# A change to a kernel

A Trainium2 kernel in raw Bass. Each change is traced through the code before it is run; then its result is given, and at the end why.

## The inputs

From the reference program:

~~~python
D_MODEL = 1024
BATCH = 1
SEQ = 256
DEPTH = 1
MEM_LEN = 256
DIFF_HEADS = 4
DIFF_HEAD_DIM = 64
DIFF_WIDTH = DIFF_HEADS * 2 * DIFF_HEAD_DIM
MOBA_HEADS = 8
MOBA_HEAD_DIM = 64
MOBA_WIDTH = MOBA_HEADS * MOBA_HEAD_DIM
MIX_WIDTH = DIFF_WIDTH + MOBA_WIDTH
MOBA_BLOCK = 256
MOBA_TOPK = 3
Q_BLOCK = 128
ROPE_THETA = 500000.0
ROT_DIM = 64 // 4
MEM_HEADS = 4
MEM_HEAD_DIM = D_MODEL // MEM_HEADS
N_EXPERTS = 32
TOP_K = 4
D_FF = D_MODEL
SWIGLU_ALPHA = 1.702
SWIGLU_LIMIT = 7.0
LN_EPS = 1e-5
RMS_EPS = 1e-5
DEEPNORM_ALPHA = (2.0 * DEPTH) ** 0.25
DEEPNORM_BETA = (8.0 * DEPTH) ** -0.25
kernel_name = "hybrid_diffattn_moba_memxattn_moe_deepnorm"
~~~

The reference program's inputs, by name, type and shape:

~~~text
x: float32 [1, 256, 1024]
mem: float32 [1, 256, 1024]
w_in: float32 [1, 1024, 3072]
diff_lambda_q1: float32 [1, 64]
diff_lambda_k1: float32 [1, 64]
diff_lambda_q2: float32 [1, 64]
diff_lambda_k2: float32 [1, 64]
diff_subln_g: float32 [1, 128]
w_mix_out: float32 [1, 1024, 1024]
ln1_g: float32 [1, 1024]
ln1_b: float32 [1, 1024]
mem_ln_g: float32 [1024]
mem_ln_b: float32 [1024]
w_mem_q: float32 [1, 1024, 1024]
w_mem_kv: float32 [1, 1024, 2048]
w_mem_o: float32 [1, 1024, 1024]
ln2_g: float32 [1, 1024]
ln2_b: float32 [1, 1024]
w_router: float32 [1, 1024, 32]
b_router: float32 [1, 32]
w_mlp1: float32 [1, 32, 1024, 2048]
b_mlp1: float32 [1, 32, 2048]
w_mlp2: float32 [1, 32, 1024, 1024]
b_mlp2: float32 [1, 32, 1024]
ln3_g: float32 [1, 1024]
ln3_b: float32 [1, 1024]
~~~

## The kernel

This version passes the check below. Parts that the changes do not touch are left out, as marked.

~~~python
from contextlib import ExitStack
import math
import numpy as np
import concourse.bass as bass
from concourse import mybir
F32 = mybir.dt.float32
F32R = mybir.dt.float32r
BF16 = mybir.dt.bfloat16
I32 = mybir.dt.int32
ALU = mybir.AluOpType
ACT = mybir.ActivationFunctionType
AX = mybir.AxisListType
ds = bass.ds
P = 128
D = 1024
S = 256
NT = S // P
KC = D // P
HD = 64
# ... lines 20 to 26 left out
E = 32
TOPK = 4
SLOTS = 64
# ... lines 30 to 46 left out
C_ID, C_IOTA, C_HOT, C_MASK, C_COS, C_SIN, C_TRI = 0, 128, 192, 225, 609, 625, 641
# ... lines 48 to 50 left out
def shape_constants():
# ... lines 52 to 58 left out
    c[:, C_IOTA:C_IOTA + SLOTS] = np.arange(SLOTS) + 1
    c[:, C_HOT:C_HOT + E + 1] = (row % E) == (np.arange(E + 1) % E)
    inv = (np.float32(500000.0) ** (-np.arange(0, 2 * ROT, 2, dtype=np.float32) / np.float32(2 * ROT))).astype(np.float32)
    ang = np.arange(S, dtype=np.float32)[:, None] * inv[None, :]
    for t in range(NT):
        c[:, C_COS + ROT * t:C_COS + ROT * (t + 1)] = np.cos(ang[P * t:P * (t + 1)])
        c[:, C_SIN + ROT * t:C_SIN + ROT * (t + 1)] = np.sin(ang[P * t:P * (t + 1)])
    return c
def plan_banks():
    plan, used, by_age = {}, [0] * 8, list(range(8))
    def take(names, allowed=range(8)):
        for name in names:
            b = next(b for b in by_age if b in allowed)
            by_age.remove(b)
            by_age.append(b)
            plan[name] = (b, used[b])
            used[b] += 1
    def tiles(*name):
        return [name + (t,) for t in range(NT)]
    def without(names):
# ... lines 79 to 86 stand in the diff
    free = without(tiles("vm", 1))
    take([("S", 14), ("S", 15), ("oT", 0, 0), ("oT", 1, 0)] + [("TA", j) for j in range(4, 8)], free)
    take(tiles("mix", 0), free)
    take([("PVT", 0), ("PVT", 1)], without(tiles("vm", 1) + tiles("mix", 0)))
    free = without(tiles("mix", 0))
    take([("TA", j) for j in range(8, 12)] + [("PVT", 2), ("PVT", 3)] + tiles("mix", 1), free)
    for name in tiles("mix", 0) + tiles("mix", 1):
        by_age.remove(plan[name][0])
        by_age.append(plan[name][0])
    take([("kmT", 0, j) for j in range(4)])
    take([("h1T", t, q) for t in range(NT) for q in range(2)])
    take([("kmT", 1, j) for j in range(4)])
    take([("qmT", 0, j) for j in range(4)] + [("MS", 0), ("MS", 1)])
    take([("qmT", 1, j) for j in range(4)] + [("TP", 0), ("TP", 1), ("MS", 2), ("MS", 3)])
    take([("PM", 0), ("TP", 2), ("PM", 1), ("TP", 3), ("PM", 2), ("PM", 3)])
    take(tiles("mo", 0))
    take(tiles("mo", 1), range(4, 8))
    for name, b in ((("rT", 0, 0), 0), (("rT", 1, 0), 1), (("rT", 0, 1), 2), (("rT", 1, 1), 3), (("lg", 0), 0), (("lg", 1), 1),
                    (("rank", 0), 2), (("rank", 1), 2)):
        take([name], [b])
    for b, (t, g) in enumerate((t, g) for t in range(NT) for g in range(2)):
        plan[("Y", t, g)] = (4 + b, used[4 + b])
    return plan, used
def decoder_layer(nc, a):
# ... lines 111 to 113 left out
    with ExitStack() as ctx:
        def sb(name, shape, dt=F32):
            return ctx.enter_context(nc.sbuf_tensor(name, shape, dt))
        def sem(name):
            return ctx.enter_context(nc.semaphore(name))
        banks = [ctx.enter_context(nc.psum_tensor(f"bank{i}", [P, 512], F32)) for i in range(8)]
        live = sb("live", [P, 6144])
        live_at = nc.sbuf_base - 4 * 6144
        scores = live[:, 0:2 * GROUP * SEG].rearrange("p (a b c) -> p a b c", a=2, b=GROUP)
        x_cols = live[:, 0:KC * S].rearrange("p (c n) -> p c n", c=KC)
        kmT = live[:, 0:KC * S].rearrange("p (c n) -> p c n", c=KC)
        qmT = live[:, KC * S:2 * KC * S].rearrange("p (c n) -> p c n", c=KC)
        pm = live[:, 4096:6144].rearrange("p (h t n) -> p h t n", h=MEM_HEADS, t=NT)
        rT = live[:, 0:2048].rearrange("p (c n) -> p c n", c=KC)
        late_tables = live[:, 2048:2048 + (KC + 2) * E].rearrange("p (c e) -> p c e", c=KC + 2)
        router_g, folded = late_tables[:, 0:KC, :], late_tables[:, KC:KC + 2, :]
        ranks_late = nc.alloc_sbuf_tensor_at("ranks_late", [P, 2, P], BF16, offset=live_at + 4 * (2048 + (KC + 2) * E))
        tri_b, ones_b = ranks_late[:, 0, :], ranks_late[:, 1, :]
        lg = live[:, 2560:2560 + NT * E].rearrange("p (t e) -> p t e", t=NT)
        best = live[:, 2624:2624 + NT * 8].rearrange("p (t e) -> p t e", t=NT)
        route = live[:, 2640:2640 + 4 * NT * E].rearrange("p (a t e) -> p a t e", a=4, t=NT)
        mask_b = live[:, 2896:2896 + NT * E // 2].bitcast(BF16).rearrange("p (t e) -> p t e", t=NT)
        h2 = live[:, 4096:6144].rearrange("p (t n) -> p t n", t=NT)
        h_parts = live[:, 0:3072].bitcast(BF16).rearrange("p (t j n) -> p t j n", t=NT, j=3)
        x_e = live[:, 3072:3584].rearrange("p (c n) -> p c n", c=KC)
# ... lines 139 to 144 stand in the diff
        bias_parts, b2 = bias_home[0:96, :], bias_home[96:P, :].bitcast(F32)
        pick = sb("pick", [P, NT, SLOTS], BF16)
        ident_b = sb("ident_b", [P, P], BF16)
        hot = sb("hot", [96, SLOTS], BF16)
        const = sb("const", [P, C_KEPT])
        pos = sb("pos", [P, NT, E + 1])
        wt = sb("wt", [P, NT, E])
        stats = sb("stats", [P, 2, 2, 6])
        mv_ln = sb("mv_ln", [P, 8, 2])
        ln_s = sb("ln_s", [P, 8, 2])
        half = sb("half", [P, 8])
        small = sb("small", [P, 16])
        sweeps_i = sb("sweeps_i", [P, 2], I32)
        lam = sb("lam", [P, 8])
        top_max = sb("top_max", [P, 4, 2, GROUP])
        sums = sb("sums", [P, 4, 2, GROUP])
        recips = sb("recips", [P, 4, 2, GROUP])
        rms = sb("rms", [P, 3, 8])
        mem_s = sb("mem_s", [P, 4, MEM_HEADS, 2])
        ident = const[:, C_ID:C_ID + P]
        iota = const[:, C_IOTA:C_IOTA + SLOTS]
# ... lines 166 to 178 left out
        left = at_place("left", [P, 2, KC, S], F32R, 12)
        left_o = left
# ... lines 181 to 204 left out
        cols2 = in_place("cols2", [P, 2, KC], F32, 5)
        router_sums = in_place("router_sums", [P, 2, E], F32, 5)
        ranks_early = in_place("ranks_early", [P, 2, P], BF16, 23)
        tri = in_place("tri", [P, P], F32, 23)
        tables_early = in_place("tables_early", [P, KC + 2, E], F32, 23)
        b_router = in_place("b_router", [P, E], F32, 23)
        wtT = at_place("turned_weights", [P, S], F32, PLACE[0])[96:P, :]
        mask = trig[:, 0:SEG]
        filled = [sem(f"bank_filled{i}") for i in range(8)]
        drained = [sem(f"bank_drained{i}") for i in range(8)]
        x_in, h_in = [sem(f"x_in{i}") for i in range(UNITS)], sem("h_in")
        first_in, first_high, first_low, x_low = sem("first_in"), sem("first_high"), sem("first_low"), sem("x_low")
        mem_in = [sem(f"mem_in{t}") for t in range(NT)]
        ident_in, const_in, tri_in = sem("ident_in"), sem("const_in"), sem("tri_in")
        gb_in, last_gb_in = sem("gb_in"), sem("last_gb_in")
        small_in, bias_in, router_in, b2_in = sem("small_in"), sem("bias_in"), sem("router_in"), sem("b2_in")
        unit_in = [sem(f"unit_in{i}") for i in range(RAW)]
        high_ready, low_ready = sem("high_ready"), sem("low_ready")
        unit_used = sem("unit_used")
# ... lines 224 to 230 stand in the diff
        var_ready, rstd_ready, ln_ready = sem("var_ready"), sem("rstd_ready"), sem("ln_ready")
        lam_sums, lam_exp = sem("lam_sums"), sem("lam_exp")
        roped, max_ready, exp_ready, mixed = sem("roped"), sem("max_ready"), sem("exp_ready"), sem("mixed")
        squared, rms_var, rms_rstd = sem("squared"), sem("rms_var"), sem("rms_rstd")
        o_ready = sem("o_ready")
        mem_max, pm_ready = sem("mem_max"), sem("pm_ready")
        best_ready, route_exp, mask_ready = sem("best_ready"), sem("route_exp"), sem("mask_ready")
        part_ready = [sem(f"part_ready{t}") for t in range(NT)]
        rest_ready = [sem(f"rest_ready{t}") for t in range(NT)]
        sweeps_ready = sem("sweeps_ready")
        piece_in = [sem(f"piece_in{i}") for i in range(NSLOT)]
        up_used, down_used, half_in = sem("up_used"), sem("down_used"), sem("half_in")
        hot_ready, hot_used = sem("hot_ready"), sem("hot_used")
        pick_ready, pick_w_ready = sem("pick_ready"), sem("pick_w_ready")
        gathered, x_e_ready = sem("gathered"), sem("x_e_ready")
        up_done, up_read = sem("up_done"), sem("up_read")
        glu_ready, sig_ready, act_ready, hid_ready = sem("glu_ready"), sem("sig_ready"), sem("act_ready"), sem("hid_ready")
        turned, back_ready = sem("turned"), sem("back_ready")
        hid_turned, hidT_ready = sem("hid_turned"), sem("hidT_ready")
# ... lines 250 to 253 left out
        def bank_for(pe, *name):
            b, n = plan[name]
            if n:
                pe.wait_ge(drained[b], n)
            return banks[b]
# ... lines 259 to 262 left out
        def wait_filled(eng, *name):
            b, n = plan[name]
            eng.wait_ge(filled[b], n + 1)
            return banks[b]
# ... lines 267 to 269 left out
        last_job = [("dq", 1), ("dk", 1), ("dv", 1), ("mq", 1), ("mk", 1), ("mv", 1), ("vm", 0, 1), ("vm", 1, 1),
# ... lines 271 to 286 left out
        def take_part(eng, part, t):
            eng.tensor_tensor(h2[:, t, :], h2[:, t, :], h_parts[:, t, part, :], ALU.subtract).then_inc(rest_ready[t], 1)
        block = ctx.enter_context(nc.Block())
        @block.sync
        def _(sp):
# ... lines 292 to 324 left out
            def free_slot(at):
# ... lines 326 to 349 left out
                elif at == 10:
                    wait_unit_used(sp, 63)
                    sp.wait_ge(ln_ready, 12)
# ... lines 353 to 372 left out
            for u in range(RAW, UNITS * len(BLOCKS)):
# ... lines 374 to 382 left out
                if u == 33:
                    sp.wait_ge(ln_ready, 4)
# ... lines 385 to 389 left out
                if u == 56:
                    sp.wait_ge(ln_ready, 8)
# ... lines 392 to 403 left out
            sweeps = sp.value_load(sweeps_i[0:1, 0:1], min_val=1, max_val=S // SLOTS)
            more = sp.value_load(sweeps_i[0:1, 1:2], min_val=0, max_val=S // SLOTS - 1)
# ... lines 406 to 417 left out
            for i, landed in enumerate((half_in, piece_in[NSLOT - 1])):
                half_piece = slice(2 * D * i, 2 * D * (i + 1))
# ... lines 420 to 423 left out
            for t in range(NT):
                for q in range(2):
                    sp.wait_ge(ln_ready, 12 + 2 * t + q + 1)
# ... lines 427 to 447 left out
        def _(pe):
            def turn_rows(name, src, t, q):
                b = bank_for(pe, name, t, q)
                for j in range(4):
                    c = 4 * q + j
                    last = pe.transpose(b[:, P * j:P * (j + 1)], src[:, t, P * c:P * (c + 1)], ident)
# ... lines 454 to 466 left out
            def project_rows(blk, act_, names, before=None, by_tile=False, between=None, chunks=range(KC)):
                b = [bank_for(pe, *names[t]) for t in range(NT)]
                for tiles in ([[0], [1]] if by_tile else [[0, 1]]):
                    for c in chunks:
                        u = UNITS * blk + c // 2
                        if tiles[0] == 0:
                            if c % 2 == 0 and u:
                                pe.wait_ge(low_ready, u + 1)
                            if before:
                                before(c)
                        if tiles[0] and between:
                            between(c)
                        for t in tiles:
                            mm = three_passes(b[t][:, :], [act_[:, part, c, P * t:P * (t + 1)] for part in range(2)],
                                              weights(u, c, slice(0, 512)), c == 0, c == KC - 1)
                            if c == KC - 1:
                                mm.then_inc(filled_by(*names[t]), 1)
                        if c % 2 and c < KC - 1 and tiles[-1] == NT - 1:
                            mm.then_inc(unit_used, 1)
            def project_cols(blk, act_, name, cb, before=None):
                b = [bank_for(pe, name, cb, j) for j in range(4)]
                for c in range(KC):
# ... lines 489 to 493 left out
                    for j in range(4):
                        mm = three_passes(b[j][:, 0:S], weights(u, c, slice(P * j, P * (j + 1))),
                                          [act_[:, part, c, :] for part in range(2)], c == 0, c == KC - 1)
                        if c == KC - 1:
                            mm.then_inc(filled_by(name, cb, j), 1)
                    if c % 2 and c < KC - 1:
                        mm.then_inc(unit_used, 1)
            def turn_heads(kind, index):
                pe.wait_ge(roped, index + 1)
                for t in range(NT):
                    b = bank_for(pe, "T" + kind, t)
                    for j in range(4):
                        last = pe.transpose(b[:, P * j:P * (j + 1)], qk_raw[:, t, index % 2, P * j:P * (j + 1)], ident)
                    last.then_inc(filled_by("T" + kind, t), 1)
            def score_pair(m):
                b = [bank_for(pe, "S", m + i) for i in range(2)]
                rows = [slice(HD * i, HD * (i + 1)) for i in range(2)]
                j = m % 8 // 2
                for i in range(2):
                    pe.matmul(b[i][:, P:SEG], qT[rows[i], j, P:S], kT[rows[i], j, :], start=True, stop=True)
                for i in range(2):
                    pe.matmul(b[i][:, 0:P], qT[rows[i], j, 0:P], kT[rows[i], j, 0:P], start=True, stop=True)\
                        .then_inc(filled_by("S", m + i), 1)
            def probs_at(j):
                return (j // 2, 2 * (j % 2)) if j < 4 else (2 + (j - 4) // 4, (j - 4) % 4)
            def turn_probs(j):
                g, i = probs_at(j)
                pe.wait_ge(mixed, g + 1)
                b = bank_for(pe, "TA", j)
                for n in range(3):
                    last = pe.transpose(b[:, P * n:P * (n + 1)], scores[:, g % 2, i, P * n:P * (n + 1)], ident)
                last.then_inc(filled_by("TA", j), 1)
            def weigh(j):
                wait_drained(pe, "TA", j)
                b = bank_for(pe, "PV", j)
# ... lines 529 to 533 left out
            def weigh_pair(p):
                b = bank_for(pe, "PVT", p)
# ... lines 536 to 538 left out
                for key, n, probs in ((0, 0, 0), (0, 1, 1), (1, 1, 2)):
                    for i, hd in enumerate(heads):
                        mm = pe.matmul(b[HD * i:HD * (i + 1), P * n:P * (n + 1)], v[:, key, 512 + HD * hd:512 + HD * (hd + 1)],
                                       aT[:, hd % GROUP, P * probs:P * (probs + 1)], start=(probs < 2), stop=(probs != 1))
                mm.then_inc(filled_by("PVT", p), 1)
            def x_split(c):
                if c == 0:
                    pe.wait_ge(first_low, 1)
                elif c == 1:
                    pe.wait_ge(low_ready, 1)
                if c % 2 == 0:
                    pe.wait_ge(x_low, c // 2 + 1)
            for i, kind in enumerate(("dq", "dk", "dv")):
                project_rows(i, left, ((kind, 0), (kind, 1)), x_split if i == 0 else None)
            pe.wait_ge(ident_in, 16)
            turn_heads("dq", 0)
            turn_heads("dk", 1)
            pe.wait_ge(ln_ready, 4)
            for t in range(NT):
                for q in range(2):
                    turn_rows("memT", mem_o, t, q)
# ... lines 560 to 568 stand in the diff
                wait_drained(pe, "dv", t)
            for j in range(3):
                turn_probs(j)
            for j in range(4):
                weigh(j)
                if j == 0:
                    turn_probs(3)
            turn_heads("mq", 2)
            turn_heads("mk", 3)
            project_rows(6, left_m, (("vm", 0, 0), ("vm", 0, 1)), turned_rows("memT"))
            b = bank_for(pe, "cs")
            pe.wait_ge(sums_ready, 1)
            pe.matmul(b[:, 0:2 * E], router_b[:, 0:P // E, :].rearrange("p c n -> p (c n)"),
                      router_sums[:, :, :].rearrange("p a n -> p (a n)"), start=True, stop=True)\
                .then_inc(filled_by("cs"), 1)
            for k in ("Tmq", "Tmk"):
                for t in range(NT):
                    wait_drained(pe, k, t)
            for m in range(8, 14, 2):
                score_pair(m)
            def values(chunks):
                project_rows(7, left_m, (("vm", 1, 0), ("vm", 1, 1)), chunks=chunks)
# ... lines 591 to 595 left out
            def mix_first(chunks):
                project_rows(8, left, (("mix", 0, 0), ("mix", 0, 1)), outputs_turned, chunks=chunks)
            values(range(2))
            score_pair(14)
            for t in range(NT):
                wait_drained(pe, "mv", t)
# ... lines 602 to 616 left out
            project_rows(9, left, (("mix", 1, 0), ("mix", 1, 1)), by_tile=True)
            project_cols(10, left_m, "kmT", 0)
            for t in range(NT):
                for q in range(2):
                    pe.wait_ge(ln_ready, 4 + 2 * t + q + 1)
                    turn_rows("h1T", h, t, q)
            project_cols(11, left_m, "kmT", 1)
            def turn_mem_probs(hd):
                pe.wait_ge(pm_ready, hd + 1)
                b = bank_for(pe, "TP", hd)
                for mt in range(2):
                    for t in range(NT):
                        n = 2 * mt + t
                        last = pe.transpose(b[:, P * n:P * (n + 1)], pm[:, hd, t, P * mt:P * (mt + 1)], ident)
                last.then_inc(filled_by("TP", hd), 1)
            def weigh_mem(hd):
                wait_drained(pe, "TP", hd)
                b = bank_for(pe, "PM", hd)
                for i in range(2):
                    c = 2 * hd + i
                    for mt in range(2):
                        mm = pe.matmul(b[:, S * i:S * (i + 1)], vm[:, mt, P * c:P * (c + 1)], pm[:, hd, mt, :],
                                       start=(mt == 0), stop=(mt == 1))
                mm.then_inc(filled_by("PM", hd), 1)
            for cb in range(2):
                project_cols(12 + cb, left, "qmT", cb, turned_rows("h1T") if cb == 0 else None)
# ... lines 643 to 645 left out
                for hd in (2 * cb, 2 * cb + 1):
# ... lines 647 to 649 left out
                    b = bank_for(pe, "MS", hd)
                    for t in range(NT):
                        for i in range(2):
                            mm = pe.matmul(b[:, S * t:S * (t + 1)], qmT[:, 2 * hd + i, P * t:P * (t + 1)],
                                           kmT[:, 2 * hd + i, :], start=(i == 0), stop=(i == 1))
                    mm.then_inc(filled_by("MS", hd), 1)
# ... lines 656 to 666 left out
                    wait_drained(pe, "PM", c // 2)
            project_rows(14, left_o, (("mo", 0, 0), ("mo", 0, 1)), mem_outputs)
            def turn_sums(t, q):
                wait_drained(pe, "mo", q, t)
                turn_rows("rT", h2, t, q)
            def between(c):
                if c == 2:
                    turn_sums(0, 0)
                    turn_sums(1, 0)
                elif c == 5:
                    turn_sums(0, 1)
            pe.wait_ge(tables_moved, 2)
            def logits(t, chunks):
                b = bank_for(pe, "lg", t)
                for c in chunks:
                    if c % 4 == 0:
                        wait_drained(pe, "rT", t, c // 4)
                    mm = pe.matmul(b[:, 0:E], rT[:, c, P * t:P * (t + 1)], router_g[:, c, :],
                                   start=(c == 0), stop=(c == KC - 1))
# ... lines 686 to 696 stand in the diff
            logits(0, range(2, KC))
            logits(1, range(KC))
            b = bank_for(pe, "rank", 0)
            pe.wait_ge(mask_ready, 1)
            pe.matmul(b[:, 0:E], tri_b[:, :], mask_b[:, 0, :], start=True, stop=True).then_inc(filled_by("rank", 0), 1)
            pe.wait_ge(drained[3], bank_jobs[3])
# ... lines 703 to 708 stand in the diff
            pe.matmul(b[:, 0:E], tri_b[:, :], mask_b[:, 1, :], start=False, stop=True)
# ... lines 710 to 722 stand in the diff
                pe.wait_ge(drained[i], bank_jobs[i])
            def gather():
                for c in range(KC):
                    for n in range(6):
                        t, part = n // 3, n % 3
                        at = 2 * P * (c // 2) + c % 2
                        mm = pe.matmul(xg[:, SLOTS * c:SLOTS * (c + 1)], h_parts[:, t, part, at:at + 2 * P - 1:2],
                                       pick[:, t, :], start=(n == 0), stop=(n == 5))
                mm.then_inc(gathered, 1)
            def scatter(first=False, last=False):
                weights, rows_out = (last_back, last_y) if last else (back, y_e)
                for t in range(NT):
                    for g in range(2):
                        if first:
                            bank_for(pe, "Y", t, g)
                        rows = slice(64 * g, 64 * g + SLOTS)
                        mm = pe.matmul(acc[t][g][:, :], weights[rows, t, :], rows_out[rows, :], start=first, stop=last)
                        if last:
                            mm.then_inc(all_added, 1)
# ... lines 742 to 746 left out
            def turn_weights():
                for t in range(NT):
                    mm = pe.transpose(xg[0:E, S + P * t:S + P * (t + 1)], wt[:, t, 0:E], ident)
                mm.then_inc(wt_turned, 1)
            def add_down_bias(t):
                pe.wait_ge(wtT_ready, 1)
                pe.wait_ge(b2_in, 16)
                for g in range(2):
                    mm = pe.matmul(acc[t][g][:, :], wtT[:, P * t:P * (t + 1)], b2[:, 512 * g:512 * (g + 1)],
                                   start=False, stop=False)
                return mm
            def turn_picks(n):
                pe.wait_ge(pick_w_ready, n)
                for t in range(NT):
                    mm = pe.transpose(xg[:, P * t:P * (t + 1)], pick_w[:, t, :], ident)
                mm.then_inc(turned, 1)
            def turn_hidden(n, to):
                pe.wait_ge(hid_ready, n)
                for q in range(4):
                    mm = pe.transpose(to[:, P * q:P * (q + 1)], glu[:, q:512:4], ident)
                mm.then_inc(hid_turned, 1)
            def up_stage(n, at, loads, earlier=None, first=False, first_sum=False, tokens=False, ending=False):
                pe.wait_ge(hot_ready, n)
                pe.wait_ge(up_read, n)
                for j in range(2):
                    for g in range(2):
                        col = 1024 * g + 512 * j
                        mm = pe.matmul(up[j][64 * g:64 * g + SLOTS, :], hot[:, :], bias_parts[:, col:col + 512],
                                       start=True, stop=False)
# ... lines 776 to 781 stand in the diff
                        pe.wait_ge(piece_in[at + k // 2], loads)
                    if first and k == 4:
                        pe.wait_ge(x_e_ready, 1)
                    for j in range(2):
                        for g in range(2):
                            col = 2048 * (k % 2) + 1024 * g + 512 * j
                            mm = pe.matmul(up[j][64 * g:64 * g + SLOTS, :], x_e[:, k, :],
                                           slot(at + k // 2)[:, col:col + 512], start=False, stop=(k == KC - 1))
                    if k % 2:
                        mm.then_inc(up_used if k < KC - 1 else up_done, 1)
                    if k == 1 and earlier is not None:
                        two_ago, one_ago = earlier
                        if two_ago is not None:
                            pe.wait_ge(y_ready, two_ago)
                            pe.wait_ge(back_ready, one_ago)
                            scatter(first=first_sum)
                    if k == 1 and ending:
                        turn_weights()
                    if k == 3 and ending:
                        pe.wait_ge(wtT_ready, 1)
                    if k == 3 and earlier is not None:
# ... lines 803 to 812 left out
            def down_stage(n, at, loads, to, between=None, halves=False):
                pe.wait_ge(hidT_ready, n)
                stationary = last_hidT if halves else hidT
                for u in range(2):
# ... lines 817 to 820 left out
                    for c in range(4):
                        if halves and u == 1 and c == 2:
                            pe.wait_ge(piece_in[at + u], loads)
                        for g in range(2):
                            mm = pe.matmul(to[64 * g:64 * g + SLOTS, :],
                                           stationary[:, P * c + 64 * u:P * c + 64 * u + SLOTS],
                                           slot(at + u)[:, D * c + 512 * g:D * c + 512 * (g + 1)],
                                           start=(u == 0 and c == 0), stop=(u == 1 and c == 3))
                    mm.then_inc(down_done if u else down_used, 1)
# ... lines 830 to 832 left out
            up_stage(1, ups[0], 16, first=True)
# ... lines 834 to 846 left out
            more = pe.value_load(sweeps_i[0:1, 1:2], min_val=0, max_val=S // SLOTS - 1)
# ... lines 848 to 872 left out
        def _(act):
            def bias_part(i):
# ... lines 875 to 878 left out
                rows = slice(0, 96 - E * i)
                act.activation(bias_parts[rows, :], bias_f[rows, :], ACT.Copy)\
                    .then_inc(bias_cast if i < 2 else bias_split, 1)
            def copy_rows(name, dst, tiles):
                for t, q in tiles:
                    b = wait_filled(act, name, t, q)
                    act.activation(dst[:, 4 * q:4 * q + 4, P * t:P * (t + 1)],
                                   b[:, :].rearrange("p (c n) -> p c n", c=4), ACT.Copy).then_inc(drained_by(name, t, q), 1)
            units = [0]
            def split(count):
                for _ in range(count):
# ... lines 890 to 894 left out
                    act.activation(w_high[:, (u + 2) % SPLIT], w_raw[:, u % RAW], ACT.Copy).then_inc(high_ready, 1)
            def split_rows(name, dst, tiles):
                for t, q in tiles:
                    b = wait_filled(act, name, t, q)
                    act.activation(dst[:, 0, 4 * q:4 * q + 4, P * t:P * (t + 1)],
                                   b[:, :].rearrange("p (c n) -> p c n", c=4), ACT.Copy).then_inc(left_high, 1)
            def copy_to(dst, *name):
                b = wait_filled(act, *name)
                act.activation(dst, b[:, 0:512], ACT.Copy).then_inc(drained_by(*name), 1)
            def copy_heads(kind):
                for t in range(NT):
# ... lines 906 to 908 left out
                    act.activation(to[:, :, P * t:P * (t + 1)], src, ACT.Copy).then_inc(drained_by("T" + kind, t), 1)
# ... lines 910 to 917 left out
            def copy_probs(j):
# ... lines 919 to 923 left out
                act.activation(aT[:, j % GROUP, :], b[:, 0:SEG], ACT.Copy).then_inc(drained_by("TA", j), 1)
# ... lines 925 to 927 left out
            def copy_cols(name, cb, dst):
                for j in range(4):
                    b = wait_filled(act, name, cb, j)
                    act.activation(dst[:, 4 * cb + j, :], b[:, 0:S], ACT.Copy).then_inc(drained_by(name, cb, j), 1)
            def split_heads(p):
                b = wait_filled(act, "PVT", p)
                act.activation(left[:, 0, 4 + p, :], b[:, 0:S], ACT.Copy).then_inc(left_high, 1)
            def split_pair(hd):
                b = wait_filled(act, "PM", hd)
                act.activation(left_o[:, 0, 2 * hd:2 * hd + 2, :], b[:, :].rearrange("p (c n) -> p c n", c=2), ACT.Copy)\
                    .then_inc(left_high, 1)
            def split_x(q):
                act.wait_ge(x_in[q], 16)
                act.activation(left[:, 0, 2 * q:2 * q + 2, :], x_cols[:, 2 * q:2 * q + 2, :], ACT.Copy).then_inc(left_high, 1)
            split_x(0)
            units[0] = 1
            for c, (landed, done) in enumerate(((first_in, first_high), (unit_in[0], high_ready))):
                act.wait_ge(landed, 16)
                act.activation(w_high[:, 2, c, :], w_raw[:, 0, c, :], ACT.Copy).then_inc(done, 1)
# ... lines 947 to 965 left out
            copy_raw(0, "mq")
            split(2)
            copy_raw(1, "mk")
            split(4)
            for t in range(NT):
                copy_to(v[:, t, 512:1024], "mv", t)
            for j in range(4):
                copy_probs(j)
            copy_heads("mq")
            copy_heads("mk")
# ... lines 976 to 996 left out
            split_rows("oT", left, BY_HALF[0:NT])
# ... lines 998 to 1013 left out
            split_rows("h1T", left, BY_TILE)
# ... lines 1015 to 1030 left out
            split_pair(0)
            copy_mem_probs(2)
            split_pair(1)
            copy_mem_probs(3)
            split_pair(2)
            split_pair(3)
            split(4)
            assert units[0] == UNITS * len(BLOCKS)
            for t in range(NT):
                act.activation(h2[:, t, :], h[:, t, :], ACT.Copy).then_inc(h1_moved, 1)
            act.wait_ge(folded_ready, 1)
            act.activation(late_tables, tables_early[:, :, :], ACT.Copy).then_inc(tables_moved, 1)
            act.activation(ranks_late[:, :, :], ranks_early[:, :, :], ACT.Copy).then_inc(tables_moved, 1)
            copy_rows("rT", rT, [(0, 0), (1, 0), (0, 1), (1, 1)])
            def h_part(part, t):
                if part:
                    act.wait_ge(rest_ready[t], part)
                else:
                    act.wait_ge(ln_ready, 8 + 2 * (t + 1))
# ... lines 1050 to 1064 stand in the diff
            last.then_inc(route_exp, 1)
            h_part(0, 1)
            h_part(1, 0)
            h_part(1, 1)
            h_part(2, 0)
            h_part(2, 1)
            def sigmoids(n):
                act.wait_ge(glu_ready, n)
                act.activation(sig, glu, ACT.Sigmoid, scale=SW_ALPHA).then_inc(sig_ready, 1)
            def copy_hidden(n, src, dst):
                act.wait_ge(hid_turned, n)
                act.activation(dst, src, ACT.Copy).then_inc(hidT_ready, 1)
            def copy_result(n, src, dst):
                act.wait_ge(down_done, n)
                act.activation(dst, src, ACT.Copy).then_inc(y_ready, 1)
            sigmoids(1)
            act.wait_ge(gathered, 2)
            take_tokens()
            act.wait_ge(sweeps_ready, 1)
            more = act.value_load(sweeps_i[0:1, 1:2], min_val=0, max_val=S // SLOTS - 1)
            with act.Fori(0, act.snap(more * E + (E - 2))) as i:
                n, one_ago = act.snap(i + 2), act.snap(i + 1)
                copy_hidden(one_ago, banks[2][:, :], hidT)
                sigmoids(n)
                act.wait_ge(gathered, act.snap(i + 3))
                take_tokens()
                act.wait_ge(hid_ready, n)
                copy_result(one_ago, banks[2][:, :], y_e)
            end, one_ago = act.snap(more * E + E), act.snap(more * E + (E - 1))
            act.wait_ge(wt_turned, 1)
            act.activation(wtT[:, :], banks[3][0:E, S:2 * S], ACT.Copy).then_inc(wtT_ready, 1)
            copy_hidden(one_ago, banks[2][:, :], hidT)
            sigmoids(end)
            copy_hidden(end, banks[0][:, :], last_hidT[:, :])
            act.wait_ge(hid_ready, end)
            copy_result(one_ago, banks[2][:, :], y_e)
            copy_result(end, banks[1][:, :], last_y[:, :])
        @block.vector
        def _(dve):
# ... lines 1104 to 1108 left out
            def copy_rows(name, dst, tiles):
                for t, q in tiles:
# ... lines 1111 to 1125 left out
            def split_rows(name, dst, tiles):
                for t, q in tiles:
                    b = wait_filled(dve, name, t, q)
                    at = (slice(4 * q, 4 * q + 4), slice(P * t, P * (t + 1)))
# ... lines 1130 to 1136 left out
            def apply_norm(n, x, src, gb=gb):
                halves = [slice(0, 512), slice(512, D)]
                for q in range(2):
# ... lines 1140 to 1143 left out
                    dve.scalar_tensor_tensor(out=x[:, halves[q]], in0=x[:, halves[q]], scalar=ln_s[:, n, 1:2],
                                             in1=gb[:, 1, halves[q]], op0=ALU.mult, op1=ALU.add).then_inc(ln_ready, 1)
            def centre(t, q):
                x = h2[:, t, 512 * q:512 * (q + 1)]
# ... lines 1148 to 1150 left out
            def stretch(t, q):
                x = h2[:, t, 512 * q:512 * (q + 1)]
                dve.wait_ge(rstd_ready, 4 + t + 1)
                dve.scalar_tensor_tensor(out=x, in0=x, scalar=ln_s[:, 4 + t, 1:2], in1=gb[:, 1, 512 * q:512 * (q + 1)],
                                         op0=ALU.mult, op1=ALU.add).then_inc(ln_ready, 1)
# ... lines 1156 to 1179 left out
            def choose_first(t):
                dve.tensor_scalar(pick_first[:, t, :], iota, pos[:, t, 0:1], None, ALU.is_equal).then_inc(first_ready, 1)
# ... lines 1182 to 1219 left out
                    dve.tensor_tensor(scores[:, g % 2, i, :], b[:, 0:SEG], mask, ALU.add).then_inc(drained_by("S", m), 1)
# ... lines 1221 to 1227 left out
            def norm_group(g):
                invert(g)
                for i in range(GROUP):
                    for t, at in enumerate((slice(0, P), slice(P, SEG))):
# ... lines 1232 to 1234 left out
            def mix_group(g):
# ... lines 1236 to 1238 left out
                parts = [(i, t, slice(0, P) if t == 0 else slice(P, SEG)) for i in (0, 2) for t in range(NT)]
# ... lines 1240 to 1243 left out
                for i, t, at in parts:
                    p0 = scores[:, g % 2, i, at]
                    last = dve.scalar_tensor_tensor(out=p0, in0=p0, scalar=recips[:, g, t, i:i + 1],
                                                    in1=scores[:, g % 2, i + 1, at], op0=ALU.mult, op1=ALU.add)
                last.then_inc(mixed, 1)
            def split_x(q):
                turns[0] += 1
                dve.wait_ge(left_high, turns[0])
                pair = slice(2 * q, 2 * q + 2)
                dve.tensor_tensor(left[:, 1, pair, :], x_cols[:, pair, :], left[:, 0, pair, :].bitcast(F32), ALU.subtract)\
# ... lines 1254 to 1295 left out
            rope(2, "mq")
            rope(3, "mk")
# ... lines 1298 to 1305 left out
            dve.tensor_copy(ident_b[:, :], ident)
# ... lines 1307 to 1323 left out
            for t in range(NT):
                for j in range(4):
                    o = mem_o[:, t, P * j:P * (j + 1)]
                    last = dve.scalar_tensor_tensor(out=o, in0=o, scalar=rms[:, 2, 4 * t + j:4 * t + j + 1], in1=sub_g[:, :],
# ... lines 1328 to 1332 left out
            split_rows("oT", left, BY_HALF[0:NT])
# ... lines 1334 to 1336 left out
            for p in range(4):
                b = wait_filled(dve, "PVT", p)
                low_part(left[:, 1, 4 + p, :], b[:, 0:S], left[:, 0, 4 + p, :], "PVT", p)
# ... lines 1340 to 1347 left out
            split_rows("h1T", left, BY_TILE)
            def bias_left(i):
                dve.wait_ge(bias_cast, i + 1)
                rows = slice(0, 64 - E * i)
# ... lines 1352 to 1381 left out
            def choose_weighted(e):
                twice = iota.rearrange("p (a n) -> p a n", a=1).broadcast_to([P, 2, SLOTS])
# ... lines 1384 to 1387 left out
            def copy_picks(to):
                dve.tensor_copy(to[:, :, :], banks[3][:, 0:S].rearrange("p (t n) -> p t n", t=NT)).then_inc(back_ready, 1)
            def mark(e):
                dve.tensor_copy(hot[:, :], const[0:96, ds(C_HOT + e, 1)].broadcast_to([96, SLOTS])).then_inc(hot_ready, 1)
# ... lines 1392 to 1395 left out
            first_halves(4, "mo", h2)
            dve.wait_ge(gb_in, 96)
            for t in range(NT):
                residual("mo", 1, t, h2)
                wait_drained(dve, "mo", 1, t)
                step(half_stats(4 + t, 1, h2[:, t, 512:1024]))
                variance(4 + t)
                dve.tensor_scalar(small[:, 6 + t:7 + t], mv_ln[:, 4 + t, 0:1], -1.0, None, ALU.mult)
                centre(t, 0)
                if t == 0:
                    stretch(0, 0)
                    centre(0, 1)
                    stretch(0, 1)
            centre(1, 1)
            dve.wait_ge(tables_moved, 2)
            token_logits(0)
            stretch(1, 0)
            place(0)
            choose_first(0)
            token_logits(1)
# ... lines 1416 to 1421 stand in the diff
            step(dve.tensor_scalar(small[:, 9:10], small[:, 8:9], float(SLOTS), 1.0, ALU.is_gt, ALU.add))
            for i in (2, 3):
                step(dve.tensor_scalar(small[:, 8 + i:9 + i], small[:, 8:9], float(SLOTS * i), small[:, 7 + i:8 + i],
                                       ALU.is_gt, ALU.add))
            dve.tensor_copy(sweeps_i[:, 0:1], small[:, 11:12])
            step(dve.tensor_scalar(small[:, 13:14], small[:, 11:12], -1.0, None, ALU.add))
            dve.tensor_copy(sweeps_i[:, 1:2], small[:, 13:14]).then_inc(sweeps_ready, 1)
            dve.wait_ge(route_exp, 1)
            step(dve.tensor_tensor(route[:, 2], route[:, 2], route[:, 1], ALU.mult))
            step(dve.tensor_reduce(small[:, 2:4], route[:, 2], AX.X, ALU.add))
            step(dve.reciprocal(small[:, 4:6], small[:, 2:4]))
            for t in range(NT):
                last = dve.tensor_scalar(wt[:, t, 0:E], route[:, 2, t, :], small[:, 4 + t:5 + t], 1.0 / ALPHA, ALU.mult, ALU.mult)
            last.then_inc(wt_ready, 1)
            step(dve.tensor_scalar(pos[:, :, E:E + 1], pos[:, :, 0:1], -float(SLOTS), None, ALU.add))
            dve.wait_ge(gathered, 1)
            for part in range(2):
                for t in range(NT):
                    dve.wait_ge(part_ready[t], part + 1)
# ... lines 1441 to 1444 left out
            sweeps = dve.value_load(sweeps_i[0:1, 0:1], min_val=1, max_val=S // SLOTS)
            with dve.Fori(0, sweeps) as s:
                with dve.Fori(0, E) as e:
                    now = dve.snap(s * E + e + 1)
                    nxt = dve.snap(now + 1)
                    dve.wait_ge(gathered, now)
# ... lines 1451 to 1457 left out
                    for n in range(2):
                        hid = banks[n][:, :].rearrange("p (j c) -> p j c", c=2)
                        last = dve.tensor_scalar(glu[:, S * n:S * (n + 1)], hid[:, :, 0], LIMIT, None, ALU.min)
                    last.then_inc(glu_ready, 1)
                    for n in range(2):
                        hid = banks[n][:, :].rearrange("p (j c) -> p j c", c=2)
# ... lines 1464 to 1473 left out
                dve.tensor_scalar(pos[:, :, :], pos[:, :, :], -float(SLOTS), None, ALU.add).then_inc(pos_moved, 1)
# ... lines 1475 to 1477 left out
            for t in range(NT):
                for q in range(2):
                    dve.wait_ge(all_added, 2 * t + q + 1)
                    last = half_stats(6 + t, q, banks[4 + 2 * t + q][:, :])
# ... lines 1482 to 1484 left out
                apply_norm(6 + t, result[:, t, :], [banks[4 + 2 * t + q][:, :] for q in range(2)], last_gb)
# ... lines 1486 to 1488 left out
def kernel(**inputs):
# ... lines 1490 to 1508 left out
    args["const"] = nc.dram_tensor("in_const", c.shape, F32, kind="ExternalInput").ap()
# ... lines 1510 to 1512 left out
~~~

## The check

Each version is built for the chip and then run in the instruction-level simulator with its race detector on. The run must end, and the outputs must be finite and agree with the reference within bounds. A version can fail by a data race, a semaphore race, a deadlock, NaN or inf, wrong values, a read of memory that it has not written, or a refusal by the build. The simulator fills memory that was never written with NaN and refuses most reads of bytes that still belong to an earlier tile. The race detector takes semaphore waits and drains, with what follows from them, as order. Queue order serves between TensorE's matmuls and transposes, except in the row-tile case below; on another engine it does not order a compute instruction's write after an earlier compute instruction's read, whatever the distance. It also counts as data races, when nothing orders them, two engines on one PSUM bank and 32-partition quadrant, reads included; two matmuls from different row tiles of one tiling mode into one bank and quadrant; and two Pool instructions in which different Q7 cores both read or both write the same 16 partitions, the cores being counted from each operand's start partition. A wait on an engine's compute instruction covers its earlier compute instructions. Most reads of SBUF or PSUM bytes last written under another tensor's name are refused, padding included.

## Change 1, to the kernel above

~~~diff
--- before.py
+++ after.py
@@ -79,8 +79,9 @@
         return [b for b in range(8) if b not in [plan[name][0] for name in names]]
     take(tiles("dq") + tiles("dk") + tiles("dv") + tiles("Tdq") + tiles("Tdk"))
     take([("memT", t, q) for t in range(NT) for q in range(2)])
-    take([("S", m) for m in range(8)])
-    take(tiles("mq") + tiles("mk") + tiles("mv"))
+    take([("S", m) for m in range(6)] + tiles("mq"))
+    take([("S", 6), ("S", 7)], without(tiles("mq")))
+    take(tiles("mk") + tiles("mv"))
     take([("TA", 0), ("TA", 1), ("TA", 2), ("PV", 0), ("TA", 3), ("PV", 1), ("PV", 2), ("PV", 3)])
     take(tiles("Tmq") + tiles("Tmk") + tiles("vm", 0) + [("cs",)])
     take([("S", m) for m in range(8, 14)] + tiles("vm", 1))
@@ -139,6 +140,7 @@
         back = live[:, 3584:3840].rearrange("p (t n) -> p t n", t=NT)
         pick_w = live[:, 3840:4096].rearrange("p (t n) -> p t n", t=NT)
         pick_first = live[:, 3840:3968].rearrange("p (t n) -> p t n", t=NT)
+        first_rows = live[:, 1536:2048]
         y_e, glu, hidT, lin = (live[:, 4096 + 512 * i:4608 + 512 * i] for i in range(4))
         sig = y_e
         bias_home = sb("bias_home", [P, 2 * FF], BF16)
@@ -224,7 +226,8 @@
         left_high = sem("left_high")
         bias_split = sem("bias_split")
         sums_ready, folded_ready = sem("sums_ready"), sem("folded_ready")
-        first_ready, first_half, x_half_ready = sem("first_ready"), sem("first_half"), sem("x_half_ready")
+        first_ready, x_half_ready = sem("first_ready"), sem("x_half_ready")
+        first_summed, first_low_half, first_high_half = sem("first_summed"), sem("first_low_half"), sem("first_high_half")
         wt_ready, wt_turned, wtT_ready = sem("wt_ready"), sem("wt_turned"), sem("wtT_ready")
         bias_cast, bias_rest = sem("bias_cast"), sem("bias_rest")
         pool_step, dve_step = sem("pool_step"), sem("dve_step")
@@ -560,9 +563,11 @@
             for k in ("Tdq", "Tdk"):
                 for t in range(NT):
                     wait_drained(pe, k, t)
-            for m in range(0, 8, 2):
+            for m in range(0, 6, 2):
                 score_pair(m)
-            project_rows(3, left, (("mq", 0), ("mq", 1)))
+            project_rows(3, left, (("mq", 0), ("mq", 1)), chunks=range(2))
+            score_pair(6)
+            project_rows(3, left, (("mq", 0), ("mq", 1)), chunks=range(2, KC))
             project_rows(4, left, (("mk", 0), ("mk", 1)))
             project_rows(5, left, (("mv", 0), ("mv", 1)))
             for t in range(NT):
@@ -686,11 +691,15 @@
                 if chunks[-1] == KC - 1:
                     mm.then_inc(filled_by("lg", t), 1)
             def gather_first(t, q):
-                for c in range(4 * q, 4 * q + 4):
-                    at = 2 * P * (c // 2) + c % 2
-                    mm = pe.matmul(banks[3 + 4 * q][:, SLOTS * c:SLOTS * (c + 1)], h2[:, t, at:at + 2 * P - 1:2],
-                                   pick_first[:, t, :], start=(t == 0 and c % 4 == 0), stop=(t == 1 and c % 4 == 3))
-                return mm
+                return pe.matmul(banks[3][64 * q:64 * q + SLOTS, :], pick_first[:, t, :], h2[:, t, 512 * q:512 * (q + 1)],
+                                 start=(t == 0), stop=(t == 1))
+            def turn_first():
+                for i in range(4):
+                    if i % 2 == 0:
+                        pe.wait_ge(first_high_half if i else first_low_half, 1)
+                    at = 2 * P * (i // 2) + i % 2
+                    mm = pe.transpose(banks[3][:, P * i:P * (i + 1)], first_rows[:, at:at + 2 * P - 1:2], ident)
+                mm.then_inc(gathered, 1)
             project_rows(15, left_o, (("mo", 1, 0), ("mo", 1, 1)), by_tile=True, between=between)
             logits(0, range(0, 2))
             turn_sums(1, 1)
@@ -703,6 +712,7 @@
             pe.wait_ge(first_ready, 1)
             pe.wait_ge(ln_ready, 10)
             gather_first(0, 0)
+            gather_first(0, 1)
             b = bank_for(pe, "rank", 1)
             pe.wait_ge(mask_ready, 3)
             pe.matmul(b[:, 0:E], ones_b[:, :], mask_b[:, 0, :], start=True, stop=False)
@@ -710,13 +720,10 @@
             pe.matmul(b[:, E:2 * E], ones_b[:, :], mask_b[:, 0, :], start=True, stop=False)
             pe.matmul(b[:, E:2 * E], ones_b[:, :], mask_b[:, 1, :], start=False, stop=True)\
                 .then_inc(filled_by("rank", 1), 1)
-            bank_for(pe, "Y", 1, 1)
-            gather_first(0, 1)
             pe.wait_ge(first_ready, 2)
-            pe.wait_ge(ln_ready, 11)
-            gather_first(1, 0).then_inc(first_half, 1)
             pe.wait_ge(ln_ready, 12)
-            gather_first(1, 1).then_inc(gathered, 1)
+            gather_first(1, 0)
+            gather_first(1, 1).then_inc(first_summed, 1)
             up, ty, xg = banks[0:2], banks[2], banks[3]
             acc = [[banks[4 + 2 * t + g] for g in range(2)] for t in range(NT)]
             for i in range(3):
@@ -776,6 +783,8 @@
                         if first and j == 0 and g == 0:
                             mm.then_inc(turned, 1)
                 mm.then_inc(hot_used, 1)
+                if first:
+                    turn_first()
                 pe.wait_ge(x_half_ready if first else x_e_ready, n)
                 for k in range(KC):
                     if k % 2 == 0:
@@ -1050,15 +1059,15 @@
                     wait_filled(act, "lg", 1)
                 act.activation(h_parts[:, t, part, :], h2[:, t, :], ACT.Copy)\
                     .then_inc(part_ready[t], 1)
-            def take_tokens(q=None):
-                chunks = slice(0, KC) if q is None else slice(4 * q, 4 * q + 4)
-                act.activation(x_e[:, chunks, :], banks[7 if q else 3][:, :].rearrange("p (c n) -> p c n", c=KC)[:, chunks, :], ACT.Copy)\
-                    .then_inc(x_half_ready if q == 0 else x_e_ready, 1)
+            def take_tokens():
+                act.activation(x_e[:, :, :], banks[3][:, :].rearrange("p (c n) -> p c n", c=KC), ACT.Copy).then_inc(x_e_ready, 1)
             h_part(0, 0)
-            act.wait_ge(first_half, 1)
-            take_tokens(0)
+            act.wait_ge(first_summed, 1)
+            act.activation(first_rows[:, 0:S], banks[3][:, 0:S], ACT.Copy).then_inc(first_low_half, 1)
             act.wait_ge(gathered, 1)
-            take_tokens(1)
+            for q in range(2):
+                act.activation(x_e[:, 4 * q:4 * q + 4, :], banks[3][:, :].rearrange("p (c a n) -> p a c n", c=4, a=2)[:, q, :, :],
+                               ACT.Copy).then_inc(x_e_ready if q else x_half_ready, 1)
             act.wait_ge(best_ready, 2)
             for t in range(NT):
                 last = act.activation(route[:, 2, t, :], lg[:, t, :], ACT.Exp, bias=small[:, t:t + 1], scale=1.0)
@@ -1416,6 +1425,8 @@
             stretch(1, 1)
             place(1)
             choose_first(1)
+            dve.wait_ge(first_summed, 1)
+            dve.tensor_copy(first_rows[:, S:2 * S], banks[3][:, S:2 * S]).then_inc(first_high_half, 1)
             b = wait_filled(dve, "rank", 1)
             dve.tensor_reduce(small[:, 8:9], b[:, E:2 * E], AX.X, ALU.max).then_inc(drained_by("rank", 1), 1)
             wait_drained(dve, "rank", 1)
~~~

### Trace

1. The hunks in order:
   - `plan_banks`: S6 and S7 are taken after mq, outside mq's banks. mk and mv follow.
   - New `first_rows = live[:, 1536:2048]`.
   - Semaphore `first_half` is replaced by `first_summed`, `first_low_half` and `first_high_half`.
   - PE: `score_pair(6)` moves between chunks 0-1 and chunks 2-7 of the mq projection.
   - PE: `gather_first` uses `pick_first` as stationary and writes bank 3, rows 64q to 64q+63. `turn_first` transposes `first_rows` back into bank 3.
   - PE: both t=0 gathers now come early. The bank 7 wait is gone, and the last gather increments `first_summed`.
   - PE: `up_stage` with `first` calls `turn_first` after the bias matmuls.
   - ACT: copies bank 3 columns 0:256 to `first_rows`, waits `gathered`, then writes `x_e` in two halves.
   - DVE: waits `first_summed`, then copies bank 3 columns 256:512 to `first_rows`.

2. Bank plan by hand.
   - The ten d and Td jobs take banks 0-7, 0, 1. memT takes 2, 3, 4, 5. The age list is then 6,7,0,1,2,3,4,5.
   - S0-S5 take 6,7,0,1,2,3 and mq takes 4,5. S6 and S7 exclude 4 and 5 and take 6,7. mk takes 0,1 and mv takes 2,3.
   - The age list ends at 4,5,6,7,0,1,2,3. The old plan (S6,S7 on 4,5; mq on 6,7) ends at the same list with the same counts, so later names keep their banks.

3. Does PE order match job numbers?
   - Bank 6 carries Tdq0 (0), S0 (1), S6 (2). `bank_for` for S6 waits `drained[6] >= 2`, meaning S0 is drained, and S0 was issued earlier.
   - Bank 4 carries dv0 (0), memT(1,0) (1), mq0 (2), so mq0 waits for 2.
   - TA0 then waits `drained[4] >= 3`, now met by the mq drain. ACT's `copy_raw(0, "mq")` stands before `copy_probs`, so that wait has a source.

4. The split mq projection.
   - The first call runs c=0 with start and c=1 with the `unit_used` increment. The second runs c=2 to 7, with the filled increment at c=7 only. Totals are unchanged.
   - `score_pair(6)` writes banks 6 and 7 while the sums stay open in banks 4 and 5. The Trainium skill's PSUM page makes the clear cover only the written bank and quadrants, so the open sums survive.
   - Could PE now wait for unit 12's low part before S6 while its producer waits for S6? The code that makes `low_ready` and the softmax order are left out, so this stays undecided.

5. Shapes of the new gather.
   - `pick_first[:, t, :]` is [128,64] stationary and `h2[:, t, 512q:512q+512]` is [128,512] moving. The output is [64,512], one bank wide.
   - q=0 covers quadrants 0 and 1; q=1 covers 2 and 3. Each starts at t=0 and accumulates at t=1, so neither start clears the other's bits.
   - h2 tile 0 is complete at `ln_ready` 10 (stretches 9 and 10) and tile 1 at 12. Both waits stand. Bank 3 is guarded by `pe.wait_ge(drained[3], bank_jobs[3])`.

6. Removed bank 7 wait: `scatter(first=True)` calls `bank_for(pe, "Y", t, g)` for all four accumulators, and nothing printed writes bank 7 in between. This closes.

7. Does `first_rows` collide in SBUF?
   - Columns 1536:2048 are `rT` chunks 6 and 7. Their last readers are `logits(0)` and `logits(1)`, issued before the gather that increments `first_summed`. Matmuls complete in program order, and both writers of `first_rows` wait for that semaphore.
   - The same bytes are `h_parts` (t=1, part 0). ACT's `h_part(0, 1)` comes after its `act.wait_ge(gathered, 1)`, which is incremented by the last transpose reading `first_rows`.
   - All names are views of `live`, and each half is written before the transposes read it. The SBUF side closes.

8. Index check.
   - `turn_first` at i takes columns 256(i//2)+i%2 in steps of 2. Row 64q+s then lands at bank column 128i+64q+s, for chunk c=4q+i.
   - ACT's `"p (c a n) -> p a c n"` with c=4, a=2 picks `[:, q]`, giving chunks 4q to 4q+3. For i=3, q=1 the offset is 512+256+1, which equals the old 256·(7//2)+1=769. Values agree.
   - i=0 and 1 read columns 0:256, and i=2 and 3 read 256:512, matching the two half semaphores.

9. Bank 3 between `first_summed` and `gathered`.
   - ACT runs `act.wait_ge(first_summed, 1)` and then reads `banks[3][:, 0:S]` on all 128 partitions.
   - DVE runs `dve.wait_ge(first_summed, 1)` and then reads `banks[3][:, S:2 * S]` on all 128 partitions.
   - Does anything order these two? Both waits are met by the same increment of `gather_first(1, 1)`. ACT increments `first_low_half`, which only PE waits for. DVE increments `first_high_half`, also waited for only by PE. Before these reads both engines depend only on earlier work. After them, PE's transposes join the two, too late to separate the reads.
   - Disjoint columns do not help. The bank is 512 fp32 columns, and both halves lie in bank 3, in all four quadrants. The Trainium skill's PSUM page states that a ScalarE read with a VectorE read on one bank and quadrant collides, even at disjoint columns. The check counts reads too. The suspicion stands on every schedule.

10. PE against DVE on bank 3.
   - `turn_first` waits `first_low_half` before i=0, and waits `first_high_half` only before i=2. Transposes i=0 and i=1 therefore write bank 3 columns 0:256 with no wait for `first_high_half`.
   - `pe.wait_ge(hot_ready, n)` might supply an order if the first `mark` follows the copy on DVE. That call is left out, but PE's wait for `drained[2]` before `up_stage` needs DVE's rank 1 reduce, which follows the copy, so this second pair is ordered. ACT's low copy is ordered before i=0 by `first_low_half`.

11. Could the moved `gathered` cause a cycle?
   - It now follows `hot_ready` 1 and `up_read` 1. A first `mark` placed after DVE's `dve.wait_ge(gathered, 1)` would hang, but its place is left out. The two copies of step 9 come before that DVE wait in any case.
   - DVE's new wait for `first_summed` needs `first_ready` 2 and `ln_ready` 12, both from lines above it (`choose_first(1)`, `stretch(1, 1)`). It also needs the two rank sums, whose input masks come from `token_logits(0)` and `token_logits(1)`, above it as well. No cycle shows there.

12. Weighing. The bank plan, indices and SBUF reuse hold. The certain fault is ACT and DVE reading bank 3 in the same quadrants, released by one semaphore with nothing between them. A hang over hidden lines in step 11 would be met after the read pair; the one in step 4 would come earlier but has no printed support. The forecast is a data race reported on PSUM bank 3.

Verdict before the run: it fails with a data race (chance of passing: 3 in 100).

### Result

The version failed with a data race.

~~~text
PsumBankConflict: PSUM bank conflict (core 0): Activation READ(bank3) and the earlier DVE READ(bank3) both use PSUM bank 3, partitions 0-31, and nothing orders them: the earlier instruction is DVE instruction #308 and engine Activation is only synchronized with DVE instructions through #307.
Prior Instruction I-4322 : DVE TensorCopy wait:S[first_summed]>=1 out=[dt.float32@live_set+1792:[[6144, 128], [1, 256]]] in=[dt.float32@bank3_set+256:[[512, 128], [1, 256]]]  update:S[first_high_half]++1
Current Instruction I-3658 : ACT Activation wait:S[first_summed]>=1 out=[dt.float32@live_set+1536:[[6144, 128], [1, 256]]] in=[dt.float32@bank3_set:[[512, 128], [1, 256]], 0, 1, 0] func=ActivationFunctionType.Copy  update:S[first_low_half]++1
~~~

## Trying a fix

Step 9 found this fault: Activation reads bank 3 columns 0:256 (I-3658) while DVE instruction #308 (I-4322) reads from column 256, both released by `first_summed`; Activation is synchronized only through #307. Splitting by quadrants separates the reads; both must precede every transpose.

~~~diff
--- before.py
+++ after.py
@@ -695,7 +695,7 @@
                                  start=(t == 0), stop=(t == 1))
             def turn_first():
+                pe.wait_ge(first_low_half, 1)
+                pe.wait_ge(first_high_half, 1)
                 for i in range(4):
-                    if i % 2 == 0:
-                        pe.wait_ge(first_high_half if i else first_low_half, 1)
                     at = 2 * P * (i // 2) + i % 2
                     mm = pe.transpose(banks[3][:, P * i:P * (i + 1)], first_rows[:, at:at + 2 * P - 1:2], ident)
@@ -1064,5 +1064,5 @@
             h_part(0, 0)
             act.wait_ge(first_summed, 1)
-            act.activation(first_rows[:, 0:S], banks[3][:, 0:S], ACT.Copy).then_inc(first_low_half, 1)
+            act.activation(first_rows[0:64, :], banks[3][0:64, :], ACT.Copy).then_inc(first_low_half, 1)
             act.wait_ge(gathered, 1)
             for q in range(2):
@@ -1427,5 +1427,5 @@
             choose_first(1)
             dve.wait_ge(first_summed, 1)
-            dve.tensor_copy(first_rows[:, S:2 * S], banks[3][:, S:2 * S]).then_inc(first_high_half, 1)
+            dve.tensor_copy(first_rows[64:P, :], banks[3][64:P, :]).then_inc(first_high_half, 1)
             b = wait_filled(dve, "rank", 1)
             dve.tensor_reduce(small[:, 8:9], b[:, E:2 * E], AX.X, ALU.max).then_inc(drained_by("rank", 1), 1)
~~~

ACT now reads quadrants 0 and 1 of bank 3 and DVE quadrants 2 and 3, so they never share one. Together they still fill all of `first_rows`, and PE waits for both before its first transpose. Neither copy needs `gathered`, so the new waits close no cycle. The remaining risk is the left-out first `mark`: if it follows DVE's wait for `gathered`, a deadlock appears. Later users of bank 3 in left-out lines weigh less. Chance of passing: 85 in 100.

The patched version passed the check.

The run confirms the cure in the simulator; the patched version was not run on a chip. ACT and DVE still copy with no wait between them, now on different quadrants of bank 3. Given up, inside `turn_first`, is the wait of transposes 0 and 1 for `first_low_half` alone. Both waits now precede them; no run tested that hunk alone, but each transpose reads all 128 rows of `first_rows`, so it adds no needless order.

## Why change 1 failed

Two engines may not use one PSUM bank × 32-partition quadrant without an order between them, two reads included. The rule is in the check, and the Trainium skill's PSUM page agrees. Before the change ACT alone read these sums, through `take_tokens`, so no second reader needed a wait.

A chip would be exposed too: the page measured ScalarE-read with VectorE-read collisions giving `PSUM_COLLISION`, status 1004, and mostly wrong data when the reads overlap. One increment releases both copies, so overlap is likely; this kernel was not run on a chip.

The trace in hindsight. The forecast was right, and step 9 decided it. Steps 4 and 11 left points open on left-out lines. The patched version keeps the moved `score_pair(6)` and the late `gathered`, so its run shows that neither deadlocks in the simulator. Step 10's second pair, PE writing bank 3 during DVE's copy, is excluded in the patched version too: PE waits for both copies before its first transpose.

To carry over. When a change shares the evacuation of one PSUM tile between ScalarE and VectorE, check whether both reads touch the same bank and quadrant and whether a wait orders them; disjoint columns and a common producer semaphore do not separate them.
